# A change to a kernel

A Trainium2 kernel in raw Bass. Each change is traced through the code before it is run; then its result is given, and at the end why.

## The inputs

From the reference program:

~~~python
D_MODEL = 1024
BATCH = 1
SEQ = 256
DEPTH = 2
GRID_W = 64
CTX_LEN = 256
N_MIXERS = 2
Q_BLOCK = 128
NORM_EPS = 1e-6
ROPE_THETA = 10000.0
N_MOD = 6
MLA_HEADS = 8
MLA_Q_RANK = 384
MLA_KV_RANK = 256
MLA_NOPE_DIM = 128
MLA_ROPE_DIM = 64
MLA_V_DIM = 128
GQA_HEADS = 8
GQA_KV_HEADS = 2
GQA_GROUP = GQA_HEADS // GQA_KV_HEADS
GQA_HEAD_DIM = 128
PEER_HEADS = 8
PEER_N_KEYS = 128
PEER_N_EXPERTS = PEER_N_KEYS * PEER_N_KEYS
PEER_KEY_DIM = 256
PEER_HALF_DIM = PEER_KEY_DIM // 2
PEER_TOPK = 16
PEER_CHUNK = 128
kernel_name = 'hybrid_mla_gqa_peer_dit'
_drawn_inputs = setup_inputs
def setup_inputs(seed: int = 0) -> dict:
    key = jax.random.key(seed)
    ks = jax.random.split(key, 64)
    counter = [0]
    def nrm(shape, scale):
        k = ks[counter[0]]
        counter[0] += 1
        return jax.random.normal(k, shape, jnp.float32) * scale
    def gain(n):
        return 1.0 + nrm((n,), 0.02)
    d = D_MODEL
    inp = {
        'x': nrm((BATCH, SEQ, d), 1.0),
        'c': nrm((BATCH, d), 1.0),
        'ctx': nrm((BATCH, CTX_LEN, d), 1.0),
        'c_ctx': nrm((d,), 1.0),
    }
    for i in range(DEPTH):
        pre = 'l%d_' % i
        inp[pre + 'ada_w'] = nrm((d, N_MOD * d), 0.5 * d ** -0.5)
        inp[pre + 'ada_b'] = nrm((N_MOD * d,), 0.01)
        inp[pre + 'norm_mix'] = gain(d)
        inp[pre + 'norm_ffn'] = gain(d)
        if i % N_MIXERS == 0:
            inp[pre + 'mla_w_in'] = nrm((d, MLA_Q_RANK + MLA_KV_RANK + MLA_ROPE_DIM), d ** -0.5)
            inp[pre + 'mla_q_norm'] = gain(MLA_Q_RANK)
            inp[pre + 'mla_w_uq'] = nrm((MLA_Q_RANK, MLA_HEADS * (MLA_NOPE_DIM + MLA_ROPE_DIM)), MLA_Q_RANK ** -0.5)
            inp[pre + 'mla_kv_norm'] = gain(MLA_KV_RANK)
            inp[pre + 'mla_w_ukv'] = nrm((MLA_KV_RANK, MLA_HEADS * (MLA_NOPE_DIM + MLA_V_DIM)), MLA_KV_RANK ** -0.5)
            inp[pre + 'mla_w_o'] = nrm((MLA_HEADS * MLA_V_DIM, d), (MLA_HEADS * MLA_V_DIM) ** -0.5)
        else:
            inp[pre + 'gqa_w_qkv'] = nrm((d, (GQA_HEADS + 2 * GQA_KV_HEADS) * GQA_HEAD_DIM), d ** -0.5)
            inp[pre + 'gqa_q_norm'] = gain(GQA_HEAD_DIM)
            inp[pre + 'gqa_k_norm'] = gain(GQA_HEAD_DIM)
            inp[pre + 'gqa_w_o'] = nrm((GQA_HEADS * GQA_HEAD_DIM, d), (GQA_HEADS * GQA_HEAD_DIM) ** -0.5)
        inp[pre + 'peer_w_query'] = nrm((d, PEER_HEADS * PEER_KEY_DIM), d ** -0.5)
        inp[pre + 'peer_k1'] = nrm((PEER_HEADS, PEER_N_KEYS, PEER_HALF_DIM), PEER_HALF_DIM ** -0.5)
        inp[pre + 'peer_k2'] = nrm((PEER_HEADS, PEER_N_KEYS, PEER_HALF_DIM), PEER_HALF_DIM ** -0.5)
        inp[pre + 'peer_u'] = nrm((PEER_N_EXPERTS, d), d ** -0.5)
        inp[pre + 'peer_v'] = nrm((PEER_N_EXPERTS, d), 1.0)
    inp['norm_out'] = gain(d)
    return inp
def setup_inputs(seed=0):
    import zlib
    import numpy as np
    out = dict(_drawn_inputs(seed))
    spreads = {}
    factors = {'l0_norm_mix': 4.983,
     'l0_mla_q_norm': 7.521,
     'l0_mla_kv_norm': 4.278,
     'l1_ada_b': 2.704,
     'l1_norm_mix': 8.0,
     'l1_gqa_q_norm': 8.0,
     'l1_gqa_k_norm': 8.0,
     'norm_out': 7.697,
     'l1_norm_ffn': 6.757}
    for name, (base, spread) in spreads.items():
        noise = np.random.default_rng([zlib.crc32(name.encode()), seed]).standard_normal(out[name].shape)
        drawn = base * np.exp(spread * noise) if base else spread * noise
        out[name] = __import__('jax').numpy.asarray(drawn.astype(out[name].dtype))
    for name, factor in factors.items():
        out[name] = (out[name] * factor).astype(out[name].dtype)
    return out
~~~

## The kernel

This version passes the check below. Parts that the changes do not touch are left out, as marked.

~~~python
import math
from contextlib import ExitStack
import numpy as np
import concourse.bass as bass
from concourse import mybir
F32, BF16, U32, I32 = mybir.dt.float32, mybir.dt.bfloat16, mybir.dt.uint32, mybir.dt.int32
ALU = mybir.AluOpType
ACT = mybir.ActivationFunctionType
AX = mybir.AxisListType
P = 128
D = 1024
KD = D // P
CTX, SEQ = 256, 256
TOK = CTX + SEQ
NC = TOK // P
CC = CTX // P
EPS = 1e-6
H = 8
NOPE, ROPE = 128, 64
QR, KVR = 384, 256
KQ, KKV = QR // P, KVR // P
HALF = 384
GKV = 2
NKEY = 128
TOPK = 16
MODW = 6 * D
# ... lines 27 to 30 left out
GRP = 4
# ... lines 32 to 34 left out
ADA_CHUNK = 512
# ... lines 36 to 44 left out
class Kernel:
# ... lines 46 to 48 left out
    def sem(self, name):
        self.names += 1
        handle = self.nc.alloc_semaphore(name=f"{name}_{self.names}")
        self.phase_sems.append(handle)
# ... lines 53 to 56 left out
    def view(self, region, at, *shape, dtype=None):
        n = int(np.prod(shape))
        v = region[:, at:at + n]
# ... lines 60 to 66 left out
    def build(self):
        nc = self.nc
        with ExitStack() as ctx:
# ... lines 70 to 74 left out
            self.hT = self.view(sb("hT", [P, KD * TOK]), 0, KD, TOK)
            self.arena = sb("arena", [P, RING * 2 * D])
            self.aux = sb("aux", [P, 7296])
            self.small = sb("small", [P, 384 + P])
            self.bank = [ctx.enter_context(nc.psum_tensor(f"bank{i}", [P, 512], F32)) for i in range(8)]
            self.loaded_x = self.lasting_sem("loaded_x")
            self.adaln()
            self.layer(0)
            self.layer(1)
            self.finish()
    @phase
    def adaln(self):
        nc, d, v = self.nc, self.dram, self.view
        slots = v(self.arena, 0, ADA_SLOTS, KD * ADA_CHUNK)
        rows = self.arena[0:2, 16384:16384 + LAYERS * MODW]
        bias = self.aux[0:2, 0:MODW]
        gains = self.h[0:2, 0:2 * LAYERS * D]
        cols, cs = v(self.small, 0, KD, 2), v(self.small, 16, KD, 2)
# ... lines 93 to 100 left out
        with nc.Block() as block:
# ... lines 102 to 122 left out
            def _(pe):
                pe.wait_ge(silu_done, 1)
                pe.sem_inc(w_free, ADA_SLOTS)
                with pe.Fori(0, LAYERS * rounds) as it:
                    for s in range(ADA_SLOTS):
                        pe.wait_ge(w_loaded[s], it * 16 + 16)
                        pe.wait_ge(bank_free, it * ADA_SLOTS + s + 1)
                        for k in range(KD):
                            last = nc.tensor.matmul(self.bank[s][0:2, :], cs[:, k, :], slots[:, s, k * ADA_CHUNK:(k + 1) * ADA_CHUNK],
                                                    start=(k == 0), stop=(k == KD - 1))
                        last.then_inc(mm_done, 1)
            @block.vector
            def _(dve_e):
                dve_e.sem_inc(bank_free, ADA_SLOTS)
                for layer in range(LAYERS):
                    dve_e.wait_ge(loaded_bias if layer == 0 else bias1_loaded, 32 if layer == 0 else 16)
                    with dve_e.Fori(0, rounds) as it:
                        for s in range(ADA_SLOTS):
                            dve_e.wait_ge(mm_done, it * ADA_SLOTS + layer * per_layer + s + 1)
                            nc.vector.tensor_tensor(rows[:, bass.ds(it * (ADA_SLOTS * ADA_CHUNK) + layer * MODW + s * ADA_CHUNK, ADA_CHUNK)],
# ... lines 143 to 145 left out
                            dve_e.sem_inc(w_free, 1)
                    dve_e.wait_ge(bank_free, ADA_SLOTS + (layer + 1) * per_layer)
                    dve_e.sem_inc(bias_used, per_layer)
                    for n, seg in enumerate((SC_A, SC_F)):
                        r = rows[:, layer * MODW + seg * D:layer * MODW + (seg + 1) * D]
                        g = gains[:, (2 * layer + n) * D:(2 * layer + n + 1) * D]
                        nc.vector.scalar_tensor_tensor(out=r, in0=r, scalar=1.0, in1=g, op0=ALU.add, op1=ALU.mult).then_inc(dve, 1)
    @phase
    def norm(self, layer, seg_sh, seg_sc, chunks, prefetch=None):
        nc, v = self.nc, self.view
        bc = v(self.arena, 0, 4, D)
        hT = self.hT
        junk = v(self.aux, 0, D)
        ssq, var, std, rstd = (v(self.small, 64 + 4 * i, NC) for i in range(4))
# ... lines 160 to 162 left out
        first, n = chunks[0], len(chunks)
        base = layer * MODW
        with nc.Block() as block:
            @block.sync
            def _(sp):
                for kd in (LAT, CON):
                    for j, seg in enumerate((seg_sc, seg_sh)):
# ... lines 170 to 174 left out
            def _(act):
                act.wait_ge(self.loaded_x, 32)
                for i, c in enumerate(chunks):
# ... lines 178 to 181 left out
                nc.scalar.activation(std[:, first:], var[:, first:], ACT.Sqrt).then_inc(sqrt_done, 1)
                for i, c in enumerate(chunks):
                    for q in range(2):
                        act.wait_ge(t_done, 2 * i + q + 1)
                        nc.scalar.copy(hT[:, 4 * q:4 * q + 4, c * P:(c + 1) * P],
                                       self.bank[(2 * i + q) % 8][:].rearrange("p (a b) -> p a b", a=4)).then_inc(t_copied, 1)
            @block.vector
            def _(dve):
                dve.wait_ge(sq_done, n)
                nc.vector.tensor_scalar(var[:, first:], ssq[:, first:], 1.0 / D, EPS, ALU.mult, ALU.add).then_inc(mean_done, 1)
                dve.wait_ge(sqrt_done, 1)
                nc.vector.reciprocal(rstd[:, first:], std[:, first:]).then_inc(rstd_done, 1)
                dve.wait_ge(rstd_done, 1)
                dve.wait_ge(bc_loaded, 64)
                for i, c in enumerate(chunks):
# ... lines 197 to 202 left out
            def _(pe):
                pe.wait_ge(self.loaded_x, 32)
                for i, c in enumerate(chunks):
                    pe.wait_ge(h_ready, i + 1)
                    for q in range(2):
                        for k in range(4):
                            kk = 4 * q + k
                            last = nc.tensor.transpose(self.bank[(2 * i + q) % 8][:, k * P:(k + 1) * P],
                                                       self.h[:, c * D + kk * P:c * D + (kk + 1) * P], self.ident[:])
                        last.then_inc(t_done, 1)
    def mla_weights(self, sp):
        v, d = self.view, self.dram
        self.w_in = v(self.arena, 21504, KD, 2 * HALF)
# ... lines 216 to 220 left out
        self.gcol = v(self.small, 80, 5)
# ... lines 222 to 231 left out
    def mla_in(self):
        nc, v, sem = self.nc, self.view, self.sem
        hT, rr = self.hT, self.rope_rows
        cT = self.cT = v(self.arena, 8192, 6, TOK)
        an = v(self.aux, 0, 2, 2 * HALF)
        kr = v(self.aux, 1536, 2, 2 * ROPE)
        junk = v(self.aux, 1792, 640)
        ssq, var, std, rstd = (v(self.small, 96 + 8 * i, NC, 2) for i in range(4))
# ... lines 240 to 242 left out
        with nc.Block() as block:
            @block.tensor
            def _(pe):
                pe.wait_ge(self.w_in_loaded, 48)
                def project(c):
                    for half in range(2):
                        if c >= 2:
                            pe.wait_ge(bank_free, c - 1)
                        for k in range(KD):
                            last = nc.tensor.matmul(self.bank[2 * (c % 2) + half][:, 0:HALF], hT[:, k, c * P:(c + 1) * P],
                                                    self.w_in[:, k, half * HALF:(half + 1) * HALF], start=(k == 0), stop=(k == KD - 1))
                        last.then_inc(a_done, 1)
                def transposes(c):
# ... lines 256 to 258 left out
                    for j in range(6):
                        last = nc.tensor.transpose(self.bank[4 + j // 3][:, (j % 3) * P:(j % 3 + 1) * P], an[:, c % 2, j * P:(j + 1) * P], self.ident[:])
                        if j % 3 == 2:
                            last.then_inc(t_done, 1)
# ... lines 263 to 284 left out
            def _(dve):
                step = 0
                for c in range(NC):
                    b1 = self.bank[2 * (c % 2) + 1]
                    dve.wait_ge(sq_done, 2 * c + 2)
                    for j, width in enumerate((QR, KVR)):
# ... lines 291 to 307 left out
                    dve.sem_inc(an_ready, 1)
                    dve.sem_inc(bank_free, 1)
# ... lines 310 to 316 left out
    def attention(self, layer, chunks, keys_of, v_rows, v_tiles_of, score_terms, scale, head_proj=None, pre=None):
        nc, v, sem = self.nc, self.view, self.sem
        probs = v(self.aux, 0, 2, TOK)
        pT = v(self.aux, 1024, 2, TOK)
        OT = self.hT
        nmax, nbias, rsum, rinv = (v(self.small, 128 + 32 * i, 32) for i in range(4))
        s_done, mx, mx_done, exp_done, rinv_done, p_ready, pt_done, pt_copied, pv_done, o_done, o_copied = (
            sem(n) for n in ("s_done", "mx", "mx_done", "exp_done", "rinv_done", "p_ready", "pt_done", "pt_copied", "pv_done", "o_done", "o_copied"))
        proj_done, proj_copied = sem("proj_done"), sem("proj_copied")
        nch = len(chunks)
        units = [(hd, c) for hd in range(H) for c in chunks]
        U = len(units)
        S_BANK, T_BANK, O_BANK = (3, 4), (5, 6), 7
        lo, hi = chunks[0] * P, (chunks[-1] + 1) * P
        with nc.Block() as block:
            @block.sync
            def _(sp):
                if pre:
                    pre("sp", sp)
                self.first_queries(layer, sp)
            @block.tensor
            def _(pe):
# ... lines 339 to 344 left out
                def scores(u):
# ... lines 346 to 348 left out
                    if u >= 2:
                        pe.wait_ge(exp_done, u - 1)
                    terms = score_terms(hd, c)
                    for i, (q, k) in enumerate(terms):
                        last = nc.tensor.matmul(self.bank[S_BANK[u % 2]][:, 0:keys_of(c)], q, k, start=(i == 0), stop=(i == len(terms) - 1))
                    last.then_inc(s_done, 1)
                def transposes(u):
# ... lines 356 to 359 left out
                    for t in range(keys_of(c) // P):
                        last = nc.tensor.transpose(self.bank[T_BANK[u % 2]][:, t * P:(t + 1) * P], probs[:, u % 2, t * P:(t + 1) * P], self.ident[:])
                    last.then_inc(pt_done, 1)
                def values(u):
                    hd, c = units[u]
                    pe.wait_ge(pt_copied, u + 1)
                    if u % nch == 0 and hd:
                        pe.wait_ge(o_copied, hd)
                    n = keys_of(c) // P
                    for t in range(n):
                        last = nc.tensor.matmul(self.bank[O_BANK][:, c * P:(c + 1) * P], v_rows(hd, t), pT[:, u % 2, t * P:(t + 1) * P],
                                                start=(t == 0), stop=(t == n - 1))
                    last.then_inc(pv_done, 1)
                if head_proj:
                    proj(0)
                for u in range(U + 2):
                    if u < U:
                        scores(u)
                        if head_proj and u % nch == 1 and units[u][0] + 1 < H:
# ... lines 379 to 384 left out
            def _(act):
                if pre:
                    pre("act", act)
                def exps(u):
# ... lines 389 to 392 left out
                    nc.scalar.activation(probs[:, u % 2, 0:keys_of(c)], self.bank[S_BANK[u % 2]][:, 0:keys_of(c)], ACT.Exp,
                                         bias=nbias[:, u:u + 1], scale=scale, accum_out=rsum[:, u:u + 1]).then_inc(exp_done, 1)
                def copy_pt(u):
# ... lines 396 to 399 left out
                    nc.scalar.copy(pT[:, u % 2, 0:keys_of(c)], self.bank[T_BANK[u % 2]][:, 0:keys_of(c)]).then_inc(pt_copied, 1)
                if head_proj:
                    head_proj("act", act, 0, proj_copied, proj_done, s_done)
                for u in range(U + 1):
                    if u < U:
                        exps(u)
                        if head_proj and u % nch == 1 and units[u][0] + 1 < H:
# ... lines 407 to 410 left out
            def _(dve):
                if pre:
                    pre("dve", dve)
                def maxima(u):
                    c = units[u][1]
                    dve.wait_ge(s_done, u + 1)
                    nc.vector.tensor_reduce(nmax[:, u:u + 1], self.bank[S_BANK[u % 2]][:, 0:keys_of(c)], AX.X, ALU.max, negate=True).then_inc(mx, 1)
                    dve.wait_ge(mx, u + 1)
                    nc.vector.tensor_scalar(nbias[:, u:u + 1], nmax[:, u:u + 1], scale, None, ALU.mult).then_inc(mx_done, 1)
                def normalise(u):
                    c = units[u][1]
                    dve.wait_ge(exp_done, u + 1)
# ... lines 423 to 426 left out
                def copy_out(hd):
                    dve.wait_ge(pv_done, nch * (hd + 1))
# ... lines 429 to 431 left out
                for u in range(U + 1):
                    if u < U:
                        maxima(u)
                        if head_proj and u % nch == 1 and units[u][0] + 1 < H:
# ... lines 436 to 438 left out
                    if u > nch and (u - 1) % nch == 0:
                        copy_out((u - 1) // nch - 1)
                if nch > 1:
                    copy_out(H - 1)
    @phase
    def mla_attention(self):
# ... lines 445 to 449 left out
        def pre(who, eng):
            if who == "sp":
                eng.dma_start(self.w_o, self.dram["w_o0"]).then_inc(self.w_o_loaded, 16)
            if who == "pe":
                eng.wait_ge(self.w_up_loaded, 64)
                for c in range(NC):
                    for n in range(2):
                        for k in range(KKV):
                            last = nc.tensor.matmul(self.bank[2 * c + n][:], cT[:, KQ + k, c * P:(c + 1) * P], self.w_uv[:, k, n * 512:(n + 1) * 512],
                                                    start=(k == 0), stop=(k == KKV - 1))
                        last.then_inc(v_done, 1)
                eng.wait_ge(v_copied, 8)
            if who == "act":
                for i in range(0, 8, 2):
                    eng.wait_ge(v_done, i + 1)
                    nc.scalar.copy(V[:, i // 2, 0:512], self.bank[i][:]).then_inc(v_copied, 1)
# ... lines 466 to 469 left out
        def head_proj(who, eng, hd, *sems):
            if who == "pe":
                done, = sems
                for j in range(3):
                    src, w, tiles = [(0, self.w_uq[:, :, hd * 256:hd * 256 + 128], KQ), (0, self.w_uq[:, :, hd * 256 + 128:hd * 256 + 256], KQ),
                                     (KQ, self.w_uk[:, :, hd * P:(hd + 1) * P], KKV)][j]
                    for k in range(tiles):
                        last = nc.tensor.matmul(self.bank[j][:], w[:, k, :], cT[:, src + k, :], start=(k == 0), stop=(k == tiles - 1))
                    last.then_inc(done, 1)
                return
            copied, done, s_done = sems
            if hd >= 2:
                eng.wait_ge(s_done, NC * (hd - 1))
            if who == "act":
                for j, dst in ((0, qn), (2, kn)):
                    eng.wait_ge(done, 3 * hd + j + 1)
                    nc.scalar.copy(dst[:, hd % 2, :], self.bank[j][:]).then_inc(copied, 1)
            else:
                eng.wait_ge(done, 3 * hd + 2)
                nc.vector.tensor_tensor(qr[:, hd % 2, :], self.bank[1][:], self.rope_cols, ALU.mult).then_inc(copied, 1)
        self.attention(
            0, list(range(NC)), lambda c: CTX if c < CC else TOK, lambda hd, t: V[:, t, hd * P:(hd + 1) * P], None,
            lambda hd, c: [(qn[:, hd % 2, c * P:(c + 1) * P], kn[:, hd % 2, 0:CTX if c < CC else TOK]),
                           (qr[:, hd % 2, c * P:(c + 1) * P], cT[:, 5, 0:CTX if c < CC else TOK])],
            1.0 / math.sqrt(NOPE + ROPE), head_proj, pre)
    def first_queries(self, layer, sp):
        v = self.view
# ... lines 497 to 506 stand in the diff
    def peer(self, layer, chunks):
        nc, v, sem = self.nc, self.view, self.sem
        nch = len(chunks)
        lead = 2 // (nch // 2)
        body = 2 * nch
        lo, hi = chunks[0] * P, (chunks[-1] + 1) * P
        ring = v(self.arena, 0, RING, 2 * D)
        scores = v(self.aux, 0, 2, NC, 2 * NKEY)
        wq, keys, diag = self.wq, self.keys, self.diag
        qT = v(self.aux, 3200, TOK)
        C = v(self.aux, 4736, TOPK, TOPK)
        OH = v(self.aux, 4992, TOPK, TOPK)
        gate_f = v(self.aux, 5248, 2, D)
        sm = self.small
        val = v(sm, 0, 2, TOPK)
        ind = v(sm, 32, 2, TOPK, dtype=U32)
        indf = v(sm, 64, 2, TOPK)
        top = v(sm, 96, TOPK)
        pos = v(sm, 112, TOPK, dtype=U32)
        posi = v(sm, 128, 2, TOPK, dtype=U32)
        sel = v(sm, 160, 2, TOPK)
# ... lines 528 to 531 left out
        iota = v(sm, 320, TOPK)
        iota_i = v(sm, 336, TOPK, dtype=I32)
        nb, es, er = sm[:, 352:353], sm[:, 354:355], sm[:, 356:357]
        before = 2 * GRP * 2 * D
        bc = v(self.arena, before, 4, D)
        gate_a = v(self.arena, before + 4 * D, 2, D)
        y = v(self.arena, before + 6 * D, 2, 512)
        junk = v(self.arena, before + 7 * D, D)
        ssq, var, std, rstd = (v(sm, 360 + 4 * i, NC) for i in range(4))
        kinds = sorted({kind(c) for c in chunks}, reverse=True)
        rows_loaded, y_done, gated, sq_done, mean_done, sqrt_done, h_ready, t_done, t_copied = (
            sem(n) for n in ("rows_loaded", "y_done", "gated", "sq_done", "mean_done", "sqrt_done", "h_ready", "t_done", "t_copied"))
        added, first_q_done, first_q_copied, first_sc_done, first_sc_copied = (
            sem(n) for n in ("added", "first_q_done", "first_q_copied", "first_sc_done", "first_sc_copied"))
        gathered = [sem(f"gathered{k}") for k in range(RING)]
        slots_free, token, idx_ready, dots_done, gelu_done, w_ready, diag_ready, acc_free = (
            sem(n) for n in ("slots_free", "token", "idx_ready", "dots_done", "gelu_done", "w_ready", "diag_ready", "acc_free"))
        chain, top_ready, exp_done, iota_done, gate_loaded = (sem(n) for n in ("chain", "top_ready", "exp_done", "iota_done", "gate_loaded"))
        wq_loaded, keys_loaded, q_done, q_copied, sc_done, sc_copied = (
            sem(n) for n in ("wq_loaded", "keys_loaded", "q_done", "q_copied", "sc_done", "sc_copied"))
        table = self.dram["uv"][layer]
# ... lines 553 to 558 stand in the diff
            return it * 4 + (2 * hd + c + first_jobs) if c < 2 else None
        with nc.Block() as block:
            @block.sync
            def _(sp):
                for kd in kinds:
                    for dst, seg in ((gate_a[:, kd, :], G_A), (bc[:, 2 * kd, :], SC_F), (bc[:, 2 * kd + 1, :], SH_F)):
                        at = layer * MODW + seg * D
                        sp.dma_start(dst, self.modd[kd:kd + 1, at:at + D].broadcast_to([P, D])).then_inc(rows_loaded, 16)
                for kd in kinds:
                    seg = layer * MODW + G_F * D
                    sp.dma_start(gate_f[:, kd, :], self.modd[kd:kd + 1, seg:seg + D].broadcast_to([P, D])).then_inc(gate_loaded, 16)
                def load(j):
                    sp.wait_ge(q_done, j)
# ... lines 572 to 581 stand in the diff
                        if j is not None:
                            load(j)
            @block.gpsimd
            def _(pool):
                nc.gpsimd.iota(iota_i, pattern=[[1, TOPK]], base=0, channel_multiplier=0).then_inc(iota_done, 1)
                with pool.Fori(0, H // 2) as it:
                    for i in range(body):
                        pool.wait_ge(idx_ready, it * body + i + 1)
                        pool.sem_inc(token, 1)
                        for g in range(NG):
                            pool.wait_ge(slots_free, it * (body * NG) + i * NG + g + 1)
                            pool.sem_inc(token, 1)
                            for k in range(g * GRP, (g + 1) * GRP):
                                nc.gpsimd.indirect_dma_start(
                                    out=ring[:, k, :], out_offset=None, in_=table,
                                    in_offset=bass.IndirectOffsetOnAxis(ap=idx[:, i % 2, k:k + 1], axis=0)).then_inc(gathered[k], 16)
            @block.tensor
            def _(pe):
                pe.sem_inc(slots_free, 2)
                def project(i, n):
                    if i >= 2:
                        pe.wait_ge(gated, 2 * i + n - 3)
                    c = chunks[i]
                    for hd in range(H):
                        last = nc.tensor.matmul(self.bank[2 * (i % 2) + n][:], self.hT[:, hd, c * P:(c + 1) * P], self.w_o[:, hd, n * 512:(n + 1) * 512],
                                                start=(hd == 0), stop=(hd == H - 1))
                    last.then_inc(y_done, 1)
                def front(i):
                    c = chunks[i]
                    pe.wait_ge(h_ready, i + 1)
                    if i == nch - 1:
                        pe.sem_inc(slots_free, NG - 2)
                    if i:
                        pe.wait_ge(t_copied, 2 * i)
                    for q in range(2):
                        for k in range(4):
                            kk = 4 * q + k
                            last = nc.tensor.transpose(self.bank[6 + q][:, k * P:(k + 1) * P], self.h[:, c * D + kk * P:c * D + (kk + 1) * P], self.ident[:])
                        last.then_inc(t_done, 1)
# ... lines 621 to 639 stand in the diff
                    for k in range(KD):
                        last = nc.tensor.matmul(Q_BANK[:, lo:hi], wq[:, k, :], self.hT[:, k, lo:hi], start=(k == 0), stop=(k == KD - 1))
                    last.then_inc(q_done, 1)
                def score(j):
                    pe.wait_ge(keys_loaded, j * 16 + 16)
                    pe.wait_ge(q_copied, j + 1)
                    for i, c in enumerate(chunks):
                        last = nc.tensor.matmul(S_BANK[:, i * NKEY:(i + 1) * NKEY], qT[:, c * P:(c + 1) * P], keys, start=True, stop=True)
                    last.then_inc(sc_done, 1)
                pe.wait_ge(self.w_o_loaded, 16)
                project(0, 0)
                project(0, 1)
                for i in range(1, nch):
                    project(i, 0)
                    if i == 1:
                        front(0)
                    project(i, 1)
                    if i >= 2:
# ... lines 658 to 669 stand in the diff
                        pe.wait_ge(acc_free, it * body + i + 1)
                        for g in range(NG):
                            pe.wait_ge(diag_ready, it * (body * NG) + i * NG + g + 1)
                            for k in range(GRP):
                                kk = g * GRP + k
                                for n in range(2):
                                    last = nc.tensor.matmul(acc[i % 2][n][:], diag[:, (g % 2) * GRP + k, :], ring[:, kk, D + n * 512:D + (n + 1) * 512],
                                                            start=(kk == 0), stop=(kk == TOPK - 1))
                            last.then_inc(slots_free, 1)
                            if j is not None and g == 0:
                                query(j)
                            if j is not None and g == 2:
                                pe.wait_ge(sc_copied, j)
                                score(j)
            @block.scalar
            def _(act):
                def copy_query(j):
                    act.wait_ge(q_done, j + 1)
                    nc.scalar.copy(qT[:, lo:hi], Q_BANK[:, lo:hi]).then_inc(q_copied, 1)
                def first_gates(u):
                    act.wait_ge(top_ready, u + 1)
                    nc.scalar.activation(gate[:, u, :], top, ACT.Exp, bias=nb, accum_out=es).then_inc(exp_done, 1)
                for i, c in enumerate(chunks):
                    act.wait_ge(added, 2 * i + 2)
                    if i:
                        act.wait_ge(sq_done, i)
                    nc.scalar.activation(junk, self.x[:, c, :], ACT.Square, accum_out=ssq[:, c:c + 1]).then_inc(sq_done, 1)
                    act.wait_ge(mean_done, i + 1)
                    nc.scalar.activation(std[:, c:c + 1], var[:, c:c + 1], ACT.Sqrt).then_inc(sqrt_done, 1)
                    for q in range(2):
                        act.wait_ge(t_done, 2 * i + q + 1)
# ... lines 701 to 720 stand in the diff
                        j = job_of(i, it)
                        for g in range(NG):
                            n = it * (body * NG) + i * NG + g
                            ks = slice(g * GRP, (g + 1) * GRP)
                            act.wait_ge(dots_done, n + 1)
                            nc.scalar.activation(w[:, u, ks], a[:, u, ks], ACT.Gelu).then_inc(gelu_done, 1)
                            act.wait_ge(w_ready, n + 1)
                            act.wait_ge(slots_free, n + 3)
                            for k in range(GRP):
                                last = nc.scalar.mul(diag[:, (g % 2) * GRP + k, :], self.ident[:], w[:, u, g * GRP + k:g * GRP + k + 1])
                            last.then_inc(diag_ready, 1)
                            if j is not None and g == 1:
                                act.wait_ge(sc_done, j)
                                copy_query(j)
                        act.wait_ge(top_ready, it * body + i + 3)
                        nc.scalar.activation(gate[:, u, :], top, ACT.Exp, bias=nb, accum_out=es).then_inc(exp_done, 1)
            @block.vector
            def _(dve):
                count = [0]
                def link(ins):
                    count[0] += 1
# ... lines 742 to 752 left out
                def choose(par, c, u):
                    for side in range(2):
                        top16(val[:, side, :], ind[:, side, :], scores[:, par, c, side * NKEY:(side + 1) * NKEY])
                    link(nc.vector.tensor_copy(indf, ind))
                    link(nc.vector.tensor_tensor(C, val[:, 0, :].unsqueeze(2).broadcast_to([P, TOPK, TOPK]),
                                                 val[:, 1, :].unsqueeze(1).broadcast_to([P, TOPK, TOPK]), ALU.add))
                    top16(top, pos, C.rearrange("p a b -> p (a b)"))
                    link(nc.vector.tensor_scalar(posi[:, 0, :], pos, 4, None, ALU.logical_shift_right))
                    link(nc.vector.tensor_scalar(posi[:, 1, :], pos, TOPK - 1, None, ALU.bitwise_and))
                    for side in range(2):
                        link(nc.vector.tensor_tensor(OH, posi[:, side, :].unsqueeze(2).broadcast_to([P, TOPK, TOPK]),
                                                     iota.unsqueeze(1).broadcast_to([P, TOPK, TOPK]), ALU.is_equal))
                        link(nc.vector.tensor_tensor(OH, OH, indf[:, side, :].unsqueeze(1).broadcast_to([P, TOPK, TOPK]), ALU.mult))
                        link(nc.vector.tensor_reduce(sel[:, side, :], OH, AX.X, ALU.add))
                    link(nc.vector.scalar_tensor_tensor(out=idx[:, u, :], in0=sel[:, 0, :], scalar=float(NKEY), in1=sel[:, 1, :], op0=ALU.mult, op1=ALU.add))
                    dve.sem_inc(idx_ready, 1)
                    link(nc.vector.tensor_scalar(nb, top[:, 0:1], -1.0, None, ALU.mult))
                    dve.sem_inc(top_ready, 1)
                def finish_gates(u):
                    link(nc.vector.reciprocal(er, es))
                    link(nc.vector.tensor_scalar(gate[:, u, :], gate[:, u, :], er, None, ALU.mult))
                def copy_scores(j, par, side):
                    dve.wait_ge(sc_done, j + 1)
                    nc.vector.tensor_copy(scores[:, par, 0:nch, side * NKEY:(side + 1) * NKEY],
                                          S_BANK[:, 0:nch * NKEY].rearrange("p (c n) -> p c n", c=nch)).then_inc(sc_copied, 1)
                    dve.wait_ge(sc_copied, j + 1)
                def first_choice(u):
                    choose(0, u, u)
                    dve.wait_ge(exp_done, u + 1)
                    finish_gates(u)
# ... lines 783 to 789 stand in the diff
                        if i:
                            dve.wait_ge(added, 2 * i + n - 1)
                        nc.vector.tensor_tensor(y[:, n, :], self.bank[2 * (i % 2) + n][:], gate_a[:, kd, n * 512:(n + 1) * 512], ALU.mult).then_inc(gated, 1)
                        dve.wait_ge(gated, 2 * i + n + 1)
                        xs = self.x[:, c, n * 512:(n + 1) * 512]
                        nc.vector.tensor_tensor(xs, xs, y[:, n, :], ALU.add).then_inc(added, 1)
                    dve.wait_ge(sq_done, i + 1)
                    nc.vector.tensor_scalar(var[:, c:c + 1], ssq[:, c:c + 1], 1.0 / D, EPS, ALU.mult, ALU.add).then_inc(mean_done, 1)
                    dve.wait_ge(sqrt_done, i + 1)
                    link(nc.vector.reciprocal(rstd[:, c:c + 1], std[:, c:c + 1]))
                    hc = self.h[:, c * D:(c + 1) * D]
                    dve.wait_ge(added, 2 * i + 2)
# ... lines 802 to 817 stand in the diff
                with dve.Fori(0, H // 2) as it:
                    for i in range(body):
                        u = i % 2
                        hd, c = place[i]
                        unit = it * body + i
                        j = job_of(i, it)
                        for g in range(NG):
                            for k in range(g * GRP, (g + 1) * GRP):
                                dve.wait_ge(gathered[k], unit * 16 + 16)
                                last = nc.vector.tensor_tensor_reduce(
                                    out=ring[:, k, 0:D], in0=ring[:, k, 0:D], in1=self.h[:, chunks[c] * D:(chunks[c] + 1) * D], scale=1.0, scalar=0.0,
                                    op0=ALU.mult, op1=ALU.add, accum_out=a[:, u, k:k + 1])
                            last.then_inc(dots_done, 1)
                            ks = slice(g * GRP, (g + 1) * GRP)
                            dve.wait_ge(gelu_done, unit * NG + g + 1)
                            nc.vector.tensor_tensor(w[:, u, ks], w[:, u, ks], gate[:, u, ks], ALU.mult).then_inc(w_ready, 1)
                        choose(place[i + 2][0] % 2, place[i + 2][1], u)
                        dve.wait_ge(exp_done, unit + 3)
                        finish_gates(u)
                        if j is not None:
                            copy_scores(j, (hd + lead) % 2, c)
                        dve.wait_ge(slots_free, unit * NG + 2 * NG)
                        for n in range(2):
                            s = acc[u][n][:]
                            link(nc.vector.tensor_tensor(s, s, gate_f[:, kind(chunks[c]), n * 512:(n + 1) * 512], ALU.mult))
                        for n in range(2):
                            xs = self.x[:, chunks[c], n * 512:(n + 1) * 512]
                            link(nc.vector.tensor_tensor(xs, xs, acc[u][n][:], ALU.add))
                        dve.sem_inc(acc_free, 1)
                        restart()
    def w_query_rows(self, layer, j):
        return self.dram["w_query"][layer, bass.ds(j, 1), :, :].rearrange("a p (k n) -> p (a k) n", k=KD)
    def key_rows(self, layer, j):
        return self.dram["keys"][layer, bass.ds(j, 1), :, :].rearrange("a p n -> p (a n)")
    def gqa_weights(self, sp):
        v, d = self.view, self.dram
        self.w_qkv = v(self.arena, 9984, KD, (H + 2 * GKV) * P)
# ... lines 855 to 863 left out
    def gqa_in(self):
# ... lines 865 to 867 left out
        qT = self.gqT = v(self.arena, 1024, H, TOK)
# ... lines 869 to 872 left out
        junk = v(self.aux, 0, NQK, P)
        ssq, var, std, rstd = (v(self.small, 128 + 40 * i, NC, NQK) for i in range(4))
# ... lines 875 to 883 left out
        with nc.Block() as block:
            @block.tensor
            def _(pe):
                pe.wait_ge(self.w_qkv_loaded, 48)
                def project(c):
                    if c >= 2:
                        pe.wait_ge(bank_free, c - 1)
                    for n in ((0, 1, 2) if c >= CC else (2,)):
                        for k in range(KD):
                            last = nc.tensor.matmul(self.bank[3 * (c % 2) + n][:], self.hT[:, k, c * P:(c + 1) * P], self.w_qkv[:, k, n * 512:(n + 1) * 512],
                                                    start=(k == 0), stop=(k == KD - 1))
                    last.then_inc(a_done, 1)
                def transposes(c):
                    pe.wait_ge(r_ready, c + 1)
                    groups = ([list(range(0, 4)), list(range(4, 8))] if c >= CC else []) + [[8, 9]]
                    for i, g in enumerate(groups):
# ... lines 900 to 902 left out
                        for jj, j in enumerate(g):
                            last = nc.tensor.transpose(self.bank[6 + n % 2][:, jj * P:(jj + 1) * P], n3[:, j, :], self.ident[:])
                        last.then_inc(t_done, 1)
# ... lines 906 to 911 left out
            def _(act):
                for c in range(NC):
# ... lines 914 to 918 left out
                    nc.scalar.copy(V[:, c, :], self.bank[3 * (c % 2) + 2][:, GKV * P:2 * GKV * P]).then_inc(v_copied, 1)
# ... lines 920 to 923 left out
            def _(dve):
# ... lines 925 to 929 left out
                for c in range(NC):
# ... lines 931 to 936 left out
                    for b, (lo, hi) in enumerate(((0, 4), (4, 8), (8, 10))):
# ... lines 938 to 942 left out
                    dve.sem_inc(bank_free, 1)
# ... lines 944 to 956 left out
                    dve.sem_inc(r_ready, 1)
                    cols = slice(c * P, (c + 1) * P)
                    groups = ([(qT, 0, 4), (qT, 4, 4)] if c >= CC else []) + [(kT, 0, 2)]
                    for i, (dst, at, m) in enumerate(groups):
                        n = t_before[c] + i
                        dve.wait_ge(t_done, n + 1)
                        nc.vector.tensor_copy(dst[:, at:at + m, cols], self.bank[6 + n % 2][:, 0:m * P].rearrange("p (a b) -> p a b", b=P)).then_inc(t_copied, 1)
# ... lines 964 to 969 left out
    def layer(self, i):
        every = list(range(NC))
        if i == 0:
            self.norm(0, SH_A, SC_A, every, self.mla_weights)
# ... lines 974 to 976 left out
        else:
            self.norm(1, SH_A, SC_A, every, self.gqa_weights)
# ... lines 979 to 983 left out
    def finish(self):
        nc, v, sem = self.nc, self.view, self.sem
        gain = v(self.arena, 0, D)
        junk = v(self.aux, 0, D)
        ssq, var, std, rstd = (v(self.small, 4 * i, CC) for i in range(4))
# ... lines 989 to 1028 left out
def kernel(**inputs):
# ... lines 1030 to 1045 left out
    arrays = {
        "c_cols": np.stack([g["c"][0], g["c_ctx"]]).reshape(2, KD, P).transpose(2, 1, 0),
        "tokens": np.concatenate([g["ctx"][0], g["x"][0]]).reshape(NC, P, D).transpose(1, 0, 2),
        "ident": np.eye(P, dtype=np.float32),
        "ada": np.concatenate([g[f"l{i}_ada_w"].reshape(KD, P, MODW // ADA_CHUNK, ADA_CHUNK).transpose(2, 1, 0, 3).reshape(-1, P, KD * ADA_CHUNK) for i in range(LAYERS)]),
# ... lines 1051 to 1064 left out
        "keys": np.stack([ahead(np.stack([g[f"l{i}_peer_k1"], g[f"l{i}_peer_k2"]], axis=1).transpose(0, 1, 3, 2).reshape(2 * H, P, NKEY)) for i in range(LAYERS)]),
        "w_query": np.stack([ahead(g[f"l{i}_peer_w_query"].reshape(KD, P, 2 * H, P).transpose(2, 1, 0, 3).reshape(2 * H, P, KD * P)) for i in range(LAYERS)]),
# ... lines 1067 to 1078 left out
~~~

## The check

Each version is built for the chip and then run in the instruction-level simulator with its race detector on. The run must end, and the outputs must be finite and agree with the reference within bounds. A version can fail by a data race, a semaphore race, a deadlock, NaN or inf, wrong values, a read of memory that it has not written, or a refusal by the build. The simulator fills memory that was never written with NaN and refuses most reads of bytes that still belong to an earlier tile. The race detector takes semaphore waits and drains, with what follows from them, as order. Queue order serves between TensorE's matmuls and transposes, except in the row-tile case below; on another engine it does not order a compute instruction's write after an earlier compute instruction's read, whatever the distance. It also counts as data races, when nothing orders them, two engines on one PSUM bank and 32-partition quadrant, reads included; two matmuls from different row tiles of one tiling mode into one bank and quadrant; and two Pool instructions in which different Q7 cores both read or both write the same 16 partitions, the cores being counted from each operand's start partition. A wait on an engine's compute instruction covers its earlier compute instructions. Most reads of SBUF or PSUM bytes last written under another tensor's name are refused, padding included.

## Change 1, to the kernel above

~~~diff
--- before.py
+++ after.py
@@ -497,10 +497,12 @@
         self.wq = v(self.aux, 2048, KD, P)
         self.keys = v(self.aux, 3072, NKEY)
         self.diag = v(self.aux, 3712, 2 * GRP, P)
-        self.wq2 = v(self.aux, 3712, KD, P)
-        self.keys2 = v(self.small, 384, NKEY)
+        self.first = [(self.wq, self.keys), (v(self.aux, 3712, KD, P), v(self.small, 384, NKEY))]
+        if layer == 1:
+            for side in range(2):
+                self.first.append((v(self.h, side * KD * P, KD, P), self.x[:, 0, side * NKEY:(side + 1) * NKEY]))
         self.first_loaded = self.lasting_sem("first_loaded")
-        for j, (wq, keys) in enumerate(((self.wq, self.keys), (self.wq2, self.keys2))):
+        for j, (wq, keys) in enumerate(self.first):
             sp.dma_start(wq, self.w_query_rows(layer, j)).then_inc(self.first_loaded, 16)
             sp.dma_start(keys, self.key_rows(layer, j)).then_inc(self.first_loaded, 16)
     @phase
@@ -553,6 +555,7 @@
         acc = ((self.bank[0], self.bank[1]), (self.bank[2], self.bank[3]))
         Q_BANK, S_BANK = self.bank[4], self.bank[5]
         first_jobs = 2 * lead
+        qT_slots = 4 // first_jobs
         place = [divmod(i, nch) for i in range(body + 2)]
         def job_of(i, it):
             hd, c = place[i]
@@ -572,10 +575,8 @@
                     sp.dma_start(wq, self.w_query_rows(layer, j)).then_inc(wq_loaded, 16)
                     sp.wait_ge(sc_done, j)
                     sp.dma_start(keys, self.key_rows(layer, j)).then_inc(keys_loaded, 16)
-                sp.sem_inc(wq_loaded, 32)
-                sp.sem_inc(keys_loaded, 32)
-                for j in range(2, first_jobs):
-                    load(j)
+                sp.sem_inc(wq_loaded, 16 * first_jobs)
+                sp.sem_inc(keys_loaded, 16 * first_jobs)
                 with sp.Fori(0, H // 2) as it:
                     for i in range(body):
                         j = job_of(i, it)
@@ -621,19 +622,19 @@
                     if i:
                         pe.wait_ge(first_q_copied, i)
                     else:
-                        pe.wait_ge(self.first_loaded, 64)
+                        pe.wait_ge(self.first_loaded, 32 * first_jobs)
                     pe.wait_ge(t_copied, 2 * i + 2)
-                    for side, weights in enumerate((wq, self.wq2)):
+                    for j, (weights, sub) in enumerate(self.first):
                         for k in range(KD):
-                            last = nc.tensor.matmul(Q_BANK[:, side * P:(side + 1) * P], weights[:, k, :], self.hT[:, k, c * P:(c + 1) * P],
+                            last = nc.tensor.matmul(Q_BANK[:, j * P:(j + 1) * P], weights[:, k, :], self.hT[:, k, c * P:(c + 1) * P],
                                                     start=(k == 0), stop=(k == KD - 1))
                     last.then_inc(first_q_done, 1)
                     pe.wait_ge(first_q_copied, i + 1)
                     if i:
                         pe.wait_ge(first_sc_copied, i)
-                    for side, sub in enumerate((keys, self.keys2)):
-                        last = nc.tensor.matmul(S_BANK[:, side * NKEY:(side + 1) * NKEY], qT[:, (2 * (i % 2) + side) * P:(2 * (i % 2) + side + 1) * P], sub,
-                                                start=True, stop=True)
+                    for j, (weights, sub) in enumerate(self.first):
+                        at = (first_jobs * (i % qT_slots) + j) * P
+                        last = nc.tensor.matmul(S_BANK[:, j * NKEY:(j + 1) * NKEY], qT[:, at:at + P], sub, start=True, stop=True)
                     last.then_inc(first_sc_done, 1)
                 def query(j):
                     pe.wait_ge(wq_loaded, j * 16 + 16)
@@ -658,12 +659,8 @@
                         front(i - 1)
                 front(nch - 1)
                 pe.wait_ge(first_sc_copied, nch)
-                pe.sem_inc(q_done, 2)
-                pe.sem_inc(sc_done, 2)
-                for j in range(2, first_jobs):
-                    query(j)
-                    pe.wait_ge(sc_copied, j)
-                    score(j)
+                pe.sem_inc(q_done, first_jobs)
+                pe.sem_inc(sc_done, first_jobs)
                 with pe.Fori(0, H // 2) as it:
                     for i in range(body):
                         j = job_of(i, it)
@@ -701,20 +698,14 @@
                         nc.scalar.copy(self.hT[:, 4 * q:4 * q + 4, c * P:(c + 1) * P],
                                        self.bank[6 + q][:].rearrange("p (a b) -> p a b", a=4)).then_inc(t_copied, 1)
                     act.wait_ge(first_q_done, i + 1)
-                    if i >= 2:
-                        act.wait_ge(first_sc_done, i - 1)
-                    nc.scalar.copy(qT[:, 2 * (i % 2) * P:2 * (i % 2 + 1) * P], Q_BANK[:, 0:2 * P]).then_inc(first_q_copied, 1)
-                    if i == 0:
-                        first_gates(0)
+                    if i >= qT_slots:
+                        act.wait_ge(first_sc_done, i + 1 - qT_slots)
+                    at = first_jobs * (i % qT_slots) * P
+                    nc.scalar.copy(qT[:, at:at + first_jobs * P], Q_BANK[:, 0:first_jobs * P]).then_inc(first_q_copied, 1)
+                    if i < 2:
+                        first_gates(i)
                 act.wait_ge(first_sc_done, nch)
-                act.sem_inc(q_copied, 2)
-                for j in range(2, first_jobs):
-                    act.wait_ge(sc_done, j)
-                    copy_query(j)
-                    if j == 2:
-                        first_gates(1)
-                if first_jobs == 2:
-                    first_gates(1)
+                act.sem_inc(q_copied, first_jobs)
                 with act.Fori(0, H // 2) as it:
                     for i in range(body):
                         u = i % 2
@@ -783,7 +774,8 @@
                 dve.wait_ge(iota_done, 1)
                 link(nc.vector.tensor_copy(iota, iota_i))
                 dve.wait_ge(rows_loaded, 3 * 16 * len(kinds))
-                for i, c in enumerate(chunks):
+                def add_and_norm(i):
+                    c = chunks[i]
                     kd = kind(c)
                     for n in range(2):
                         dve.wait_ge(y_done, 2 * i + n + 1)
@@ -802,16 +794,25 @@
                     link(nc.vector.scalar_tensor_tensor(out=hc, in0=self.x[:, c, :], scalar=rstd[:, c:c + 1], in1=bc[:, 2 * kd, :],
                                                         op0=ALU.mult, op1=ALU.mult))
                     nc.vector.tensor_tensor(hc, hc, bc[:, 2 * kd + 1, :], ALU.add).then_inc(h_ready, 1)
+                def first_scores(i):
                     dve.wait_ge(first_sc_done, i + 1)
-                    nc.vector.tensor_copy(scores[:, 0, i, :], S_BANK[:, 0:2 * NKEY]).then_inc(first_sc_copied, 1)
+                    nc.vector.tensor_copy(scores[:, 0:lead, i, :], S_BANK[:, 0:first_jobs * NKEY].rearrange("p (a n) -> p a n", a=lead)).then_inc(first_sc_copied, 1)
                     dve.wait_ge(first_sc_copied, i + 1)
-                    if i == 0:
-                        first_choice(0)
-                first_choice(1)
-                dve.sem_inc(sc_copied, 2)
+                    if i < 2:
+                        choose(0, i, i)
+                        dve.wait_ge(exp_done, i + 1)
+                        finish_gates(i)
+                add_and_norm(0)
+                first_scores(0)
+                add_and_norm(1)
+                if nch > 2:
+                    add_and_norm(2)
+                for i in range(1, nch):
+                    first_scores(i)
+                    if i + 2 < nch:
+                        add_and_norm(i + 2)
+                dve.sem_inc(sc_copied, first_jobs)
                 dve.wait_ge(h_ready, nch)
-                for j in range(2, first_jobs):
-                    copy_scores(j, (j // 2) % 2, j % 2)
                 restart()
                 dve.wait_ge(gate_loaded, 16 * len(kinds))
                 dve.sem_inc(acc_free, 2)
~~~

### Trace

Step 1. The hunks, in order.
- `first_queries`: builds `self.first`; layer 1 gains two pairs, weights in `self.h` columns 0..2047 and keys in `self.x[:, 0, 0:256]`.
- `peer`: `qT_slots = 4 // first_jobs`.
- SP: the early `load(j)` calls go; `wq_loaded` and `keys_loaded` are raised by `16 * first_jobs`.
- PE `front`: waits `first_loaded` for `32 * first_jobs`; up to four query groups in bank 4 and four score matmuls in bank 5.
- PE: early `query`/`score` go; `q_done` and `sc_done` are raised by `first_jobs`.
- ACT: copies `first_jobs * P` columns into `qT`; runs `first_gates(i)` for `i < 2` inside the chunk loop.
- DVE: the loop splits into `add_and_norm` and `first_scores`, reordered; early `copy_scores` go.

Step 2. Sizes. `lead = 2 // (nch // 2)`: nch=4 gives lead 1, first_jobs 2, qT_slots 2; nch=2 gives 2, 4, 1. The calls to `peer` in `layer` are left out. Layer 0's attention covers `list(range(NC))`, four chunks, and the two entries of `self.first` in layer 0 fit only first_jobs=2, so nch=4. Layer 1's four entries fit nch=2.

Step 3. Do the new homes in layer 1 hold live data? The weights take h columns 0..1023 and 1024..2047. With chunks 2 and 3, `hc` uses 2048..4095, so the two do not meet. `x[:, 0, 0:256]` belongs to context chunk 0, which a two-chunk layer 1 peer does not touch. Whether unseen lines of `gqa_in` keep something in h cannot be told. On the printed lines, `attention` reads neither buffer.

Step 4. Are the DMA counts right? Layer 1 issues 4 pairs x 2 x 16 = 128, and `32 * first_jobs` is 128. Layer 0 issues 64 and waits for 64. Both agree.

Step 5. Do the four groups in bank 4 harm one another? Each group runs its 8 `k` steps to the end before the next `start`. The Trainium skill's PSUM page states that the first matmul of a group clears written bits over the bank, not data, so the finished columns survive. 4 x 128 fp32 fills exactly 2 KiB. The score matmuls are single-step groups, and their 512 columns fit bank 5.

Step 6. `qT` holds 512 columns at 3200..3711. In layer 1 the one slot is columns 0..511, and reuse waits `first_sc_done` at `i + 1 - 1`, that is 1 for i=1. In layer 0 the slot is 256 columns, and i=2 waits for 1. Slot reuse follows the last read.

Step 7. Removed loads. The first in-loop job is j=first_jobs. `load(j)` waits `q_done` and `sc_done` at first_jobs, given by `pe.sem_inc` after `pe.wait_ge(first_sc_copied, nch)`. The copies follow the score matmuls, and a wait on a compute instruction covers earlier compute ones on its engine, so `wq` and `keys` are free by then. `wq_loaded` starts at 16*first_jobs and `query(j)` waits j*16+16, so each needs its own load.

Step 8. Score copy shape. The output `scores[:, 0:lead, i, :]` is [P, lead, 256]; the input with `a=lead` is [P, lead, 256]. j=2*head+side gives the right head order.

Step 9. Now the order of engines in layer 0, nch=4. DVE runs AN0, FS0, AN1, AN2 (by `if nch > 2`), FS1, AN3, FS2, FS3, where AN is `add_and_norm` and FS is `first_scores`. PE runs project(0,0), (0,1), (1,0), front(0), project(1,1), (2,0), (2,1), front(1), and so on. ACT runs chunk 0, 1, 2, 3.

First trip: AN0 gives `added`=2, ACT squares, DVE gives `mean_done`, ACT gives `sqrt_done`, DVE gives `h_ready`=1. front(0) runs, ACT copies the transposes and queries, and PE gives `first_sc_done`=1. ACT enters `first_gates(0)` and waits `top_ready` >= 1. DVE is in FS0: `choose(0, 0, 0)` gives `top_ready`=1, ACT gives `exp_done`=1, and `finish_gates(0)` proceeds. This trip ends cleanly.

Step 10. Second trip. AN1 needs `y_done` 3 and 4; project(1,1) follows front(0), which has finished. ACT chunk 1 waits `added` 4, squares (`sq_done`=2), and gives `sqrt_done`=2. AN1 ends with `h_ready`=2. project(2,0) and (2,1) wait `gated` 1 and 2, already met, so `y_done` reaches 6. front(1) then transposes. ACT copies (`t_copied`=4), waits `first_q_done` 2 and copies the queries; `first_sc_copied` is 1 from FS0, so PE gives `first_sc_done`=2. ACT then reaches `if i < 2: first_gates(i)` with i=1: `act.wait_ge(top_ready, u + 1)`, that is `top_ready` >= 2.

Step 11. Who gives `top_ready` 2? The only increment is `dve.sem_inc(top_ready, 1)` in `choose`. The calls before the loop sit in FS0 and FS1. FS1 comes after AN2 in the DVE stream.

Can AN2 finish without ACT? It does its two halves, giving `added`=6, then meets `dve.wait_ge(sq_done, i + 1)` with i=2: `sq_done` >= 3. The third Square is in ACT's chunk 2 iteration, after `first_gates(1)` in the same stream. The value is 2.

So ACT waits for `top_ready` 2, held behind AN2 on DVE; DVE waits for `sq_done` 3, held behind `first_gates(1)` on ACT. No other engine raises either semaphore in the printed lines, and the ACT loop body is printed whole. The cycle does not depend on timing. The former code gave `first_gates(1)` only after the chunk loop, and `first_choice(1)` followed all four chunks, so it had no such cycle.

Step 12. Remaining places. In layer 1, nch=2 skips AN2: AN0, FS0, AN1, FS1; ACT's `first_gates(1)` then meets `choose(0, 1, 1)` with nothing between. That layer would run, but it comes after layer 0. Before the stall, AN2 overwrites `y` behind `added` waits and reads banks 0 and 1 after `y_done`; no unordered access shows there.

Step 13. Weighing. The space, counts and shapes hold. The circular wait between ACT and DVE at chunk 2 of layer 0 is certain on every schedule, and no earlier fault was found. The forecast is a deadlock in the first `peer` phase.

Verdict before the run: it deadlocks (chance of passing: 3 in 100).

### Result

The version deadlocked.

~~~text
DeadlockException: Deadlock detected!
simulate(): machine quiescent with 9 timeline(s) still parked — deadlock:
  Core 0: DVE waits for ACT, ACT waits for DVE.
  The program has branches, so an instruction said to be still to come may never run.
  Core 0: DVE is stuck at I-3748 (TensorScalarPtr, kernel.py:789): sq_done_58 (Sem104) is 2 and must be >= 3. ACT I-3216 (Activation, kernel.py:693) would add 1, but comes 2 instructions after I-3213, where ACT is stuck; 1 more instruction would add to it.
  Core 0: ACT is stuck at I-3213 (Activation, kernel.py:688): top_ready_94 (Sem144) is 1 and must be >= 2. DVE I-3814 (EventSemaphore, just before kernel.py:763) would add 1, but comes 34 instructions after I-3748, where DVE is stuck; 8 more instructions would add to it.
  Core 0: PE is stuck at I-2641 (EventSemaphore, just before kernel.py:620): h_ready_61 (Sem107) is 2 and must be >= 3. DVE I-3755 (TensorTensor, kernel.py:796) would add 1, but comes 4 instructions after I-3748, where DVE is stuck; 1 more instruction would add to it.
  Core 0: SP is stuck at I-7743 (FusedRegOps, just before kernel.py:575): q_done_100 (Sem150) is 0 and must be >= 2. PE I-2706 (EventSemaphore, just after kernel.py:637) would add 2, but comes 58 instructions after I-2641, where PE is stuck; 4 more instructions would add 
~~~

## Trying a fix

Steps 10 and 11 found this: ACT in `first_gates(1)` reads `top_ready` 1 and needs 2, while DVE in `add_and_norm(2)` reads `sq_done` 2 and needs 3. PE (`h_ready` 2 of 3) and SP (`q_done` 0 of 2) only follow; the message is cut within SP's line. With four chunks, `first_gates(1)` must follow ACT's third Square and Sqrt.

~~~diff
--- before.py
+++ after.py
@@ -694,4 +694,6 @@
                     act.wait_ge(mean_done, i + 1)
                     nc.scalar.activation(std[:, c:c + 1], var[:, c:c + 1], ACT.Sqrt).then_inc(sqrt_done, 1)
+                    if i == 2:
+                        first_gates(1)
                     for q in range(2):
                         act.wait_ge(t_done, 2 * i + q + 1)
@@ -703,5 +705,5 @@
                     at = first_jobs * (i % qT_slots) * P
                     nc.scalar.copy(qT[:, at:at + first_jobs * P], Q_BANK[:, 0:first_jobs * P]).then_inc(first_q_copied, 1)
-                    if i < 2:
+                    if i == 0 or nch == 2:
                         first_gates(i)
                 act.wait_ge(first_sc_done, nch)
~~~

ACT now gives `sq_done` 3 and `sqrt_done` 3 before it waits for `top_ready` 2. DVE can finish `add_and_norm(2)` and reach `first_scores(1)`, whose input `first_sc_done` 2 is already due from chunk 1. Each `first_gates` still runs once, in order; with two chunks the order stays. PE's projections need only `gated` values from finished chunks. The main risk is layer 1, which this deadlock hid: unseen lines may still use `self.h` when the weights land. Chance of passing: 84 in 100.

The patched version passed the check.

The run shows that both layers run to the end and that the outputs agree with the reference within bounds. It also bears out the placement in `self.h`, a risk that the forecast tied to left-out lines; the patched version was not run on a chip. The patch cures the fault and drops no part of the change. "Must follow" holds only while DVE keeps its order: `first_scores(1)` ahead of `add_and_norm(2)` would also break the cycle, giving up that overlap.

## Why change 1 failed

The deciding rule comes from the code: each engine runs its own stream, and a wait holds back everything behind it, so two engines deadlock when each stands at a wait whose increment the other has queued behind its own wait. Before the change, ACT ran `first_gates(1)` after its chunk loop, and DVE ran `first_choice(1)` after its own. The Trainium skill's PSUM page calls the ScalarE and VectorE queues strict FIFO, so a chip would hang as well (not run).

The trace in hindsight. The forecast was right, and steps 10 and 11 decided it. The sums of steps 4, 6, 10 and 11 hold when recounted: `first_loaded` 64 and 128, `qT` 512 columns, `added` 6, `y_done` 6.

Step 2 inferred four chunks in layer 0 and two in layer 1 with the calls left out; SP's line in the message supports first_jobs 2 in the phase that stalled. Step 3's doubt about left-out users of `self.h` in layer 1 was not settled by the run that stalled. The patched version keeps that placement and passed, so the doubt did not bear out.

To carry over. When one engine's loop is split and reordered for overlap, write out beside it the streams of the engines that it exchanges semaphores with. Check that no wait needs an increment that is queued behind a wait which itself needs, directly or through another engine, an increment that comes after the first wait.
